# A change to a kernel

A Trainium2 kernel in Tile for eight cores. Each change is traced through the code before it is run; then its result is given, and at the end why.

## The inputs

From the reference program:

~~~python
D_MODEL = 1024
BATCH = 1
SEQ = 512
DEPTH = 2
HEAD_DIM = 64
ROPE_THETA = 10000.0
LN_EPS = 1e-5
A_HEADS = 8
MOBA_BLOCK = 256
MOBA_TOPK = 3
MOBA_Q_CHUNK = 32
B_HEADS = 8
B_KV_HEADS = 2
SWA_WINDOW = 128
C_HEADS = 8
C_NOPE_DIM = 64
C_ROPE_DIM = 32
C_V_DIM = 64
C_KV_LATENT = 128
IDX_HEADS = 8
IDX_DIM = 32
DSA_TOPK = 256
DSA_Q_CHUNK = 128
D_HEADS = 8
SB_Q_BLOCK = 128
MIX_WIDTH = A_HEADS * HEAD_DIM + B_HEADS * HEAD_DIM
EVEN_SIZES = (A_HEADS * HEAD_DIM, A_HEADS * HEAD_DIM, A_HEADS * HEAD_DIM,
              B_HEADS * HEAD_DIM, B_KV_HEADS * HEAD_DIM, B_KV_HEADS * HEAD_DIM, MIX_WIDTH)
ODD_SIZES = (C_HEADS * C_NOPE_DIM, C_HEADS * C_ROPE_DIM, C_KV_LATENT, C_ROPE_DIM,
             IDX_HEADS * IDX_DIM, IDX_DIM, IDX_HEADS,
             D_HEADS * HEAD_DIM, D_HEADS * HEAD_DIM, D_HEADS * HEAD_DIM, MIX_WIDTH)
EVEN_IN = sum(EVEN_SIZES)
ODD_IN = sum(ODD_SIZES)
DEEPNORM_ALPHA = (2 * DEPTH) ** 0.25
DEEPNORM_BETA = (8 * DEPTH) ** -0.25
def setup_float32(seed: int = 0) -> dict:
    key = jax.random.key(0)
    ks = jax.random.split(key, 13)
    n_even = (DEPTH + 1) // 2
    n_odd = DEPTH // 2
    def nrm(k, shape, s):
        return jax.random.normal(k, shape, jnp.float32) * s
    return {
        'x': nrm(ks[0], (BATCH, SEQ, D_MODEL), 1.0),
        'c': nrm(ks[1], (BATCH, D_MODEL), 1.0),
        'w_ada': nrm(ks[2], (DEPTH, D_MODEL, 3 * D_MODEL), 0.1 * D_MODEL ** -0.5),
        'b_ada': nrm(ks[3], (DEPTH, 3 * D_MODEL), 0.01),
        'w_in_even': nrm(ks[4], (n_even, D_MODEL, EVEN_IN), D_MODEL ** -0.5),
        'sink_logits': nrm(ks[5], (n_even, B_HEADS), 1.0),
        'w_in_odd': nrm(ks[6], (n_odd, D_MODEL, ODD_IN), D_MODEL ** -0.5),
        'kv_norm_g': 1.0 + nrm(ks[7], (n_odd, C_KV_LATENT), 0.02),
        'w_uk': nrm(ks[8], (n_odd, C_HEADS, C_KV_LATENT, C_NOPE_DIM), C_KV_LATENT ** -0.5),
        'w_uv': nrm(ks[9], (n_odd, C_HEADS, C_KV_LATENT, C_V_DIM), C_KV_LATENT ** -0.5),
        'w_out': nrm(ks[10], (DEPTH, MIX_WIDTH, D_MODEL), MIX_WIDTH ** -0.5 * DEEPNORM_BETA),
        'ln_g': 1.0 + nrm(ks[11], (DEPTH, D_MODEL), 0.02),
        'ln_b': nrm(ks[12], (DEPTH, D_MODEL), 0.02),
    }
def setup_float32(seed=0):
    import zlib
    import numpy as np
    out = dict(_drawn_inputs(seed))
    spreads = {}
    factors = {'b_ada': 8.0, 'sink_logits': 8.0, 'kv_norm_g': 8.0, 'w_uk': 2.813}
    for name, (base, spread) in spreads.items():
        noise = np.random.default_rng([zlib.crc32(name.encode()), seed]).standard_normal(out[name].shape)
        drawn = base * np.exp(spread * noise) if base else spread * noise
        out[name] = __import__('jax').numpy.asarray(drawn.astype(out[name].dtype))
    for name, factor in factors.items():
        out[name] = (out[name] * factor).astype(out[name].dtype)
    return out
def setup_inputs():
    return {k: jnp.asarray(v).astype(jnp.bfloat16) for k, v in setup_float32(0).items()}
~~~

## The kernel

This version passes the check below. Parts that the changes do not touch are left out, as marked.

~~~python
import ml_dtypes
import numpy as np
import concourse.bass as bass
from concourse import mybir
ACT = mybir.ActivationFunctionType
ALU = mybir.AluOpType
AX = mybir.AxisListType
BF = mybir.dt.bfloat16
FH = mybir.dt.float16
F32 = mybir.dt.float32
CORES = ("core_a", "core_b", "hbm")
ALPHA = 4.0 ** 0.25
EPS = 1e-5
BIG = 1e9
def input_shard_spec():
    return {
        "w_ada": (None, None, CORES),
        "b_ada": (None, CORES),
        "sink_logits": (None, CORES),
    }
def _tables():
    t = {}
# ... lines 23 to 44 left out
    sb = np.where(q >= k, -BIG, 0.0)
# ... lines 46 to 52 left out
    for u in range(4):
        for h in range(8):
            m2[:, u * 8 + h] = (p // 64 + 2 * u == h)
    negsel = np.where(q % 32 == k % 32, -BIG, 0.0)
    t["c1"] = np.concatenate([swap32, sb, negtri, sel, negsel, m2, blk2, blk4], 1)
    cm = []
    for r in range(8):
        cm.append(np.where(pos[None, :] > (32 * r + 256 * (p % 64 // 32) + p % 32)[:, None], -30.0, 0.0))
    t["cm"] = np.concatenate(cm, 0)
    half = p[:, None] // 64
    cols = []
    for i in range(3):
        for c in range(2):
            cols.append(5.0 ** -(i + 1) * (1 + 2 * half + c))
    cols.append(1.0 + half)
    cols.append(np.tile(np.arange(1, 9), (128, 1)))
    t["ks"] = np.concatenate(cols, 1)
    f32 = ("ks", "own32")
    f16 = ("rope64",)
    return {n: a.astype(np.float32 if n in f32 else np.float16 if n in f16 else ml_dtypes.bfloat16) for n, a in t.items()}
def kernel(tc, ins, outs):
    nc = tc.nc
    RG = [list(range(8))]
    tb = {n: nc.inline_tensor(np.ascontiguousarray(a), name="tb_" + n) for n, a in _tables().items()}
    pid = nc.sync.partition_id()
    V, S, T, P = nc.vector, nc.scalar, nc.tensor, nc.gpsimd
    SYNC = mybir.DependencyInfo(mybir.DependencyClass.Sync, mybir.DependencyReason.DATA)
    with (
        tc.sbuf_pool(name="k", bufs=1) as kp,
        tc.sbuf_pool(name="w", bufs=2) as wp,
        tc.psum_pool(name="pm", bufs=4) as pm,
        tc.psum_pool(name="pt", bufs=2) as pt,
        tc.psum_pool(name="po", bufs=1) as po,
        tc.psum_pool(name="pd", bufs=1) as pd,
    ):
        S.preload_act_table_set("natural_log_exp_and_others")
        gates = []
        def dma(out, in_):
            d = nc.sync.dma_start(out=out, in_=in_)
            for g in gates:
                tc.add_manual_dep(d.ins, g.ins.name, SYNC, reason="order of the loads")
            return d
        def gate_loads(*insts):
            gates[:] = list(insts)
        def sb(shape, dt, name, tag=None):
            return kp.tile(shape, dt, name=name, tag=tag or name)
        recv0 = sb([128, 8, 3], F32, "recv0")
        recv0b = sb([128, 8, 3], F32, "recv0b")
        oR0 = sb([128, 8, 64], FH, "oR0")
        hR = [sb([128, 4, 2, 8, 32], FH, "hR%d" % i) for i in range(2)]
        ikR = sb([128, 2, 2, 8, 32], FH, "ikR")
        shR = sb([128, 2, 2, 8, 32], FH, "shR")
        oR1 = sb([64, 8, 64], FH, "oR1")
        yR = [sb([128, 8, 256], BF, "yR%d" % i) for i in range(2)]
        cc_cm = tc.collective(replica_groups=RG, shared_outs=[t[:] for t in (recv0, recv0b, oR0, hR[0], hR[1], ikR, shR, oR1, yR[0], yR[1])], sems=10)
        cc = cc_cm.__enter__()
        def bcast(out, in_, sem, **kw):
            inc = cc.remote_dma_broadcast_einops(out, in_, remote_sem=cc.sems[sem], **kw)
            cc.wait_inc(cc.sems[sem], inc, acquire=[out])
        rows0 = sb([16, 128], BF, "rows0")
        dma(out=rows0[0:8, :], in_=ins["c"][0].rearrange("(k p) -> k p", p=128))
        dma(out=rows0[8:14, :], in_=ins["b_ada"].rearrange("l (j p) -> (l j) p", p=128))
        identt = sb([128, 128], BF, "ident")
        dma(out=identt[:], in_=tb["ident"][:])
        ident = identt[:]
        wadat = sb([128, 2, 8, 384], BF, "wadat", "wada")
        wada = [wadat[:, l] for l in range(2)]
        wav = ins["w_ada"].rearrange("l (k p) d -> l p k d", p=128)
        for i in range(2):
            dma(out=wada[0][:, 4 * i:4 * i + 4, :], in_=wav[0][:, 4 * i:4 * i + 4, :])
        xs = sb([128, 4, 1024], BF, "xs", "xs")
        xv = ins["x"][0].rearrange("(t p) d -> p t d", p=128)
        for hf in range(2):
            dma(out=xs[:, :, 512 * hf:512 * hf + 512], in_=xv[:, :, 512 * hf:512 * hf + 512])
        ones = sb([128, 512], BF, "ones")
        V.memset(ones[:], 1.0)
        mones = sb([128, 128], BF, "mones")
        P.memset(mones[:], -1.0)
        eps = sb([128, 1], F32, "eps")
        V.memset(eps[:], EPS)
        def warm(rhs, n):
            dmy = pd.tile([128, 512], F32, name="dmy", tag="dmy")
            for _ in range(n):
                T.matmul(dmy[:, 0:rhs.shape[1]], lhsT=ones[0:rhs.shape[0], 0:128], rhs=rhs, start=True, stop=True)
        def fill(bank, rhs, n):
            for _ in range(n):
                T.matmul(bank[:, 0:rhs.shape[1]], lhsT=ones[:, 0:128], rhs=rhs, start=True, stop=True)
        def silu_parts(cl, w, nm, p1=128):
            e = wp.tile([128, w], F32, name="e" + nm, tag="e%d" % w)
            S.activation(e[0:p1, :], cl, ACT.Exp, scale=-1.0)
            S.activation(e[0:p1, :], e[0:p1, :], ACT.Ln, bias=1.0)
            s = wp.tile([128, w], FH, name="s" + nm, tag="s%d" % w)
            S.activation(s[0:p1, :], e[0:p1, :], ACT.Exp, scale=-1.0)
            return s
        E = mybir.EngineType
        man = tc.manual_schedule(engines={E.PE, E.DVE, E.Activation, E.Pool})
        man.__enter__()
        warm(ones[:], 6)
        pr0 = pt.tile([128, 16], BF, name="pr0", tag="t")
        T.transpose(pr0[:, 0:14], rows0[0:14, :], ident[0:14, 0:14])
        r0 = sb([128, 14], F32, "r0")
        V.tensor_copy(r0[:], pr0[:, 0:14])
        cl = sb([128, 8], F32, "clc")
        V.tensor_scalar(cl[:], r0[:, 0:8], -40.0, None, ALU.max)
        sg = silu_parts(cl[:], 8, "c")
        cond = sb([128, 8], FH, "cond")
        V.tensor_tensor(cond[:], r0[:, 0:8], sg[:], ALU.mult)
        def ada_send(l, recv, sem):
            ps = pt.tile([128, 4], F32, name="pada", tag="t")
            for j in range(3):
                for k in range(8):
                    T.matmul(ps[:, j:j + 1], lhsT=wada[l][:, k, 128 * j:128 * j + 128], rhs=cond[:, k:k + 1], start=(k == 0), stop=(k == 7))
            pay = sb([128, 3], F32, "adapay%d" % l)
            last = V.tensor_tensor(pay[:], ps[:, 0:3], r0[:, 8 + 3 * l:11 + 3 * l], ALU.add)
            bcast(recv[:], pay[:], sem, repeat="R p f -> S p R f")
            return last
        def ada_mod(l, recv):
            mod = recv[:].rearrange("p a b -> p (a b)")
            sc1 = sb([128, 8], F32, "sc1_%d" % l)
            V.tensor_scalar(sc1[:], mod[:, 8:16], 1.0, None, ALU.add)
            g1 = sb([128, 8], F32, "g1_%d" % l)
            V.tensor_scalar(g1[:], mod[:, 16:24], 1.0, None, ALU.add)
            return mod[:, 0:8], sc1, g1
        warm(ones[:], 5)
        sent0 = ada_send(0, recv0, 0)
        gate_loads(sent0)
        we = ins["w_in_even"][0].rearrange("(k p) d -> p k d", p=128)
        kvg = nc.sync.snap(pid // 4)
        wq = sb([128, 8, 128], BF, "wq")
        wk = sb([128, 8, 128], BF, "wk")
        wv = sb([128, 8, 128], BF, "wv")
        wg = sb([128, 8, 128], BF, "wg")
        dma(out=wq[:, :, 0:64], in_=we[:, :, bass.ds(pid * 64, 64)])
        dma(out=wq[:, :, 64:128], in_=we[:, :, bass.ds(pid * 64 + 1536, 64)])
        dma(out=wk[:, :, 0:64], in_=we[:, :, bass.ds(pid * 64 + 512, 64)])
        dma(out=wk[:, :, 64:128], in_=we[:, :, bass.ds(kvg * 64 + 2048, 64)])
        c0 = sb([128, 384], BF, "c0")
        dma(out=c0[:], in_=tb["c0"][:])
        rope64 = sb([128, 1024], FH, "rope64")
        dma(out=rope64[:], in_=tb["rope64"][:])
        snk = sb([1, 1], BF, "snk")
        dma(out=snk[:], in_=ins["sink_logits"][:, :])
        dma(out=wg[:, :, 0:64], in_=we[:, :, bass.ds(pid * 64 + 2304, 64)])
        dma(out=wg[:, :, 64:128], in_=we[:, :, bass.ds(pid * 64 + 2816, 64)])
        dma(out=wv[:, :, 0:64], in_=we[:, :, bass.ds(pid * 64 + 1024, 64)])
        dma(out=wv[:, :, 64:128], in_=we[:, :, bass.ds(kvg * 64 + 2176, 64)])
        xo = sb([64, 1024], BF, "xo", "xo")
        for a in range(2):
            dma(out=xo[32 * a:32 * a + 32, :], in_=ins["x"][0][bass.ds(pid * 32 + 256 * a, 32), :])
        rows1 = sb([32, 128], BF, "rows1")
        dma(out=rows1[0:8, :], in_=ins["ln_g"][0].rearrange("(k p) -> k p", p=128))
        dma(out=rows1[8:16, :], in_=ins["ln_b"][0].rearrange("(k p) -> k p", p=128))
        dma(out=rows1[16:17, :], in_=ins["kv_norm_g"][:, :])
        dma(out=wada[1], in_=wav[1])
        wi = ins["w_in_odd"][0].rearrange("(k p) d -> p k d", p=128)
        OQN, OQR, OCKV, OCKR, OIQ, OIK, OIW, ODQ, ODK, ODV, OG = np.cumsum([0, 512, 256, 128, 32, 256, 32, 8, 512, 512, 512]).tolist()
        c1 = sb([128, 678], BF, "c1")
        dma(out=c1[:], in_=tb["c1"][:])
        w_ik1 = sb([128, 8, 32], BF, "w_ik1")
        dma(out=w_ik1[:], in_=wi[:, :, OIK:OIK + 32])
        own32 = sb([128, 128], F32, "own32")
# ... lines 214 to 243 left out
        for kk in range(4):
            px = pm.tile([128, 2, 512], BF, name="px", tag="mm")
# ... lines 246 to 255 left out
        for k in range(8):
            px, u = pxs[k // 2], k % 2
            if k in (1, 4, 6):
                S.activation(hT[:, k, :], px[:, u, :], ACT.Identity, bias=sh0[:, k:k + 1], scale=sc0[:, k:k + 1])
            else:
                V.tensor_scalar(hT[:, k, :], px[:, u, :], sc0[:, k:k + 1], sh0[:, k:k + 1], ALU.mult, ALU.add)
        def proj(w, M, rhs_of, name):
            ps = pm.tile([128, 512], F32, name=name, tag="mm")
            for k in range(8):
                T.matmul(ps[0:M, :], lhsT=w[:, k, 0:M], rhs=rhs_of(k), start=(k == 0), stop=(k == 7))
            return ps
        def rope(out, ps, swap, cos, sin, nm):
            raw = wp.tile([128, 512], FH, name="raw" + nm)
            S.copy(raw[:], ps[:])
            sw = pt.tile([128, 512], F32, name="sw" + nm, tag="t")
            T.matmul(sw[:], lhsT=swap, rhs=raw[:], start=True, stop=True)
            t1 = wp.tile([128, 512], FH, name="t1" + nm)
            V.tensor_tensor(t1[:], raw[:], cos, ALU.mult)
            t2 = wp.tile([128, 512], FH, name="t2" + nm)
            V.tensor_tensor(t2[:], sw[:], sin, ALU.mult)
            V.tensor_tensor(out, t1[:], t2[:], ALU.add)
        def gate_silu(ps, nm, p1=128):
            cl = wp.tile([128, 512], FH, name="cl" + nm, tag="clg")
            V.tensor_scalar(cl[0:p1, :], ps[0:p1, :], -40.0, None, ALU.max)
            s = silu_parts(cl[0:p1, :], 512, nm, p1)
            g = sb([128, 512], FH, "gate" + nm)
            V.tensor_tensor(g[0:p1, :], cl[0:p1, :], s[0:p1, :], ALU.mult)
            return g
# ... lines 284 to 287 left out
        def rope_a(ps):
            raw = wp.tile([128, 512], FH, name="rawa")
            S.copy(raw[:], ps[:])
            return raw
        def rope_b(raw):
            sw = pt.tile([128, 512], F32, name="swa", tag="t")
            T.matmul(sw[:], lhsT=swap64, rhs=raw[:], start=True, stop=True)
            return sw
        ropet = sb([128, 4, 512], FH, "ropet", "zc")
        def rope_c(o, raw, sw, i):
            V.tensor_tensor(ropet[:, i, :], raw[:], cos, ALU.mult)
            V.tensor_tensor(ropet[:, i + 1, :], sw[:], sin, ALU.mult)
            V.tensor_tensor(o, ropet[:, i, :], ropet[:, i + 1, :], ALU.add)
# ... lines 301 to 304 left out
        pk = pm.tile([128, 512], F32, name="pk", tag="mm")
# ... lines 306 to 313 left out
        pg = pd.tile([128, 512], F32, name="pg", tag="dmy")
# ... lines 315 to 319 left out
        clg = wp.tile([128, 512], FH, name="cl0", tag="clg")
        V.tensor_scalar(clg[:], pg[:], -40.0, None, ALU.max)
        eg0 = wp.tile([128, 512], F32, name="eg0", tag="e512")
        S.activation(eg0[:], clg[:], ACT.Exp, scale=-1.0)
        psv = pd.tile([128, 4, 128], F32, name="psv", tag="dmy")
        def psv_mm(t):
            for k in range(8):
                T.matmul(psv[:, t, :], lhsT=hT[:, k, 128 * t:128 * t + 128], rhs=wv[:, k, :], start=(k == 0), stop=(k == 7))
        def gated(oT, src, gate, t, p0, p1):
            return V.tensor_tensor(
                oT[p0:p1, 4 * (t % 2):4 * (t % 2) + 4, t // 2, :],
                src.rearrange("p (s b) -> p s b", b=32),
                gate[p0:p1, 128 * t:128 * t + 128].rearrange("p (s b) -> p s b", b=32),
                ALU.mult,
            )
        A = [dict() for _ in range(4)]
        sm_ = sb([128, 8], F32, "sm_")
        def f_S(t):
# ... lines 338 to 343 left out
            sA = d["sA"] = po.tile([128, 512], F32, name="sA1", tag="o") if t == 1 else pm.tile([128, 512], F32, name="sA", tag="mm")
            T.matmul(sA[:, 0:nA], lhsT=qT[0:64, q0:q0 + 128], rhs=kT[0:64, 0:nA], start=True, stop=False)
            T.matmul(sA[:, q0:nA], lhsT=ident, rhs=caus, start=False, stop=True)
            sB = d["sB"] = pt.tile([128, 512], F32, name="sB1", tag="t") if t == 1 else pm.tile([128, 512], F32, name="sB", tag="mm")
            T.matmul(sB[:, nB:nB + 1], lhsT=ones[0:1, 0:128], rhs=snk8[:], start=True, stop=True)
            T.matmul(sB[:, 0:nB], lhsT=qT[64:128, q0:q0 + 128], rhs=kT[64:128, k0:nA], start=True, stop=False)
            if t > 0:
                T.matmul(sB[:, 0:128], lhsT=ident, rhs=prevm, start=False, stop=False)
            T.matmul(sB[:, nB - 128:nB], lhsT=ident, rhs=caus, start=False, stop=True)
        def f_MX(t):
            d = A[t]
            mx = sb([128, 2], F32, "mx%d" % t)
            nb = d["nb"] = sb([128, 2], F32, "nb%d" % t)
            V.tensor_reduce(mx[:, 0:1], d["sA"][:, 0:d["nA"]], AX.X, ALU.max)
            V.tensor_reduce(mx[:, 1:2], d["sB"][:, 0:d["nB"] + 1], AX.X, ALU.max)
            V.tensor_scalar(nb[:], mx[:], -0.125, None, ALU.mult)
        def f_EX(t):
            d = A[t]
            nA, nB, nb = d["nA"], d["nB"], d["nb"]
            pe = d["pe"] = sb([128, nA + nB + 2], FH, "pe%d" % t)
            sm = sm_[:, 2 * t:2 * t + 2]
            S.activation(pe[:, 0:nA], d["sA"][:, 0:nA], ACT.Exp, bias=nb[:, 0:1], scale=0.125, accum_out=sm[:, 0:1])
            S.activation(pe[:, nA:nA + nB + 1], d["sB"][:, 0:nB + 1], ACT.Exp, bias=nb[:, 1:2], scale=0.125, accum_out=sm[:, 1:2])
        def f_TP(t):
            d = A[t]
            pT = d["pT"] = pt.tile([128, 6, 128], FH, name="pT", tag="t")
            for j in range((d["nA"] + d["nB"]) // 128):
                T.transpose(pT[:, j, :], d["pe"][:, 128 * j:128 * j + 128], identh[:])
        def f_EV(t, act=False):
            d = A[t]
            ja, jb = d["nA"] // 128, (d["nA"] + d["nB"]) // 128
            pTs = d["pTs"] = sb([128, jb, 128], FH, "pTs%d" % t)
            (S.copy if act else V.tensor_copy)(pTs[:], d["pT"][:, 0:jb, :])
            d.update(ja=ja, jb=jb)
        def f_PV(t):
            d = A[t]
            ja, jb = d["ja"], d["jb"]
            oo = d["oo"] = pm.tile([128, 2, 64], F32, name="oo", tag="mm")
            for j in range(ja, jb):
                T.matmul(oo[:, 1, :], lhsT=d["pTs"][:, j, :], rhs=vv[:, d["k0"] // 128 + j - ja, 64:128], start=(j == ja), stop=(j == jb - 1))
            for j in range(ja):
                T.matmul(oo[:, 0, :], lhsT=d["pTs"][:, j, :], rhs=vv[:, j, 0:64], start=(j == 0), stop=(j == ja - 1))
        def f_RN(t):
            d = A[t]
            on = d["on"] = sb([128, 2, 64], FH, "on%d" % t)
            V.tensor_tensor(on[:], d["oo"][:], rc[:, 2 * t:2 * t + 2].unsqueeze(2).to_broadcast([128, 2, 64]), ALU.mult)
        def f_TO(t):
            T.transpose(ot[:, t, :], A[t]["on"][:].rearrange("p a b -> p (a b)"), identh[:])
        def f_GT(t):
            return gated(oT0, ot[:, t, :], gate0, t, 0, 128)
# ... lines 394 to 425 left out
        sg0 = wp.tile([128, 512], FH, name="sg0", tag="s512")
        S.activation(sg0[:], eg0[:], ACT.Exp, scale=-1.0)
        ot = po.tile([128, 4, 128], FH, name="ot", tag="o")
        for t in (3, 2, 1, 0):
# ... lines 430 to 457 left out
        pr1 = pt.tile([128, 32], BF, name="pr1", tag="t")
# ... lines 459 to 461 left out
        pxo = pt.tile([128, 8, 64], BF, name="pxo", tag="t")
# ... lines 463 to 478 left out
        for k in range(8):
            if k % 2 == 0:
                yps = pm.tile([128, 2, 64], F32, name="yps", tag="mm")
# ... lines 482 to 484 left out
        st = pt.tile([128, 2, 64], F32, name="st", tag="t")
        for i in range(4):
            c = slice(2 * i, 2 * i + 2)
            for k in range(2 * i, 2 * i + 2):
                V.scalar_tensor_tensor(z32[:, k, :], ypss[i][:, k % 2, :], g0[:, k:k + 1], ax0[:, k, :], ALU.mult, ALU.add)
            (V.tensor_copy if i == 3 else S.copy)(zz[:, c, 0, :], z32[:, c, :])
            S.activation(zz[:, c, 1, :], z32[:, c, :], ACT.Square, scale=1.0 / 16)
            for k in range(2 * i, 2 * i + 2):
                T.matmul(st[:].rearrange("p a b -> p (a b)"), lhsT=lnones[:], rhs=zz[:, k, :, :].rearrange("p a b -> p (a b)"), start=(k == 0), stop=(k == 7))
        warm(wo0[:, 0, 0:512], 14)
        def rstd_of(out, var):
            S.activation(out, var, ACT.Ln, bias=eps[:])
            S.activation(out, out, ACT.Exp, scale=-0.5)
        sh1, sc1, g1 = ada_mod(1, recv0b)
        A1 = sb([128, 8], F32, "A1")
# ... lines 500 to 522 left out
        for k in range(2, 4):
            S.activation(h32[:, k, :], xn[:, k, :], ACT.Identity, bias=B1[:, k:k + 1], scale=A1[:, k:k + 1])
        V.tensor_tensor(h32[:, c1_], h32[:, c1_], varb, ALU.mult)
        V.tensor_tensor(h32[:, c1_], h32[:, c1_], B1[:, c1_].unsqueeze(2).to_broadcast([128, 4, 64]), ALU.add)
# ... lines 527 to 531 left out
        def hr_send(hf):
            bcast(hR[hf][:], hL[:, 4 * hf:4 * hf + 4, :].rearrange("p k (a b) -> p k a b", a=2), 3 + 5 * hf, repeat="R p k a b -> S p k a R b")
# ... lines 534 to 538 left out
        p1 = pm.tile([128, 64], F32, name="p1", tag="mm")
        p2s = [pm.tile([128, 2, 64], F32, name="p2", tag="mm") for _ in range(2)]
        def proj_half(out, lhs_of, hl):
            for k in range(8):
                T.matmul(out, lhsT=lhs_of(k), rhs=hs[hl][:, k, :], start=(hl == 0 and k == 0), stop=(hl == 1 and k == 7))
        def ro_a(ps, n, nm, dt=F32):
            raw = sb([128, n, 64], dt, "raw" + nm)
            S.copy(raw[:], ps)
            return raw
        def ro_b(raw, n, nm, dt=F32):
            sw = pt.tile([128, n, 64], F32, name="sw" + nm, tag="t")
            T.matmul(sw[:].rearrange("p a b -> p (a b)"), lhsT=(swap32f[:] if dt == F32 else swap32), rhs=raw[:].rearrange("p a b -> p (a b)"), start=True, stop=True)
            return sw
        def ro_c1(raw, n, nm, dt=F32):
            t1 = sb([128, n, 64], dt, "t1" + nm)
            V.tensor_tensor(t1[:], raw[:], own32[:, 0:64].unsqueeze(1).to_broadcast([128, n, 64]), ALU.mult)
            return t1
        def ro_c2(t1, sw, n, nm, dt=F32, out=None):
            t2 = sb([128, n, 64], dt, "t2" + nm)
            V.tensor_tensor(t2[:], sw[:], own32[:, 64:128].unsqueeze(1).to_broadcast([128, n, 64]), ALU.mult)
            V.tensor_tensor(t1[:] if out is None else out, t1[:], t2[:], ALU.add)
        def w_iq_of(u):
            return lambda k: w_iq[:, k, u, :, :].rearrange("p d c -> p (d c)")
# ... lines 562 to 586 left out
        piq = pt.tile([64, 8], F32, name="piq", tag="t")
# ... lines 588 to 593 left out
        p1b = pm.tile([128, 2, 64], F32, name="p1b", tag="mm")
# ... lines 595 to 598 left out
        piw = pt.tile([128, 8], F32, name="piw", tag="t")
        T.matmul(piw[:], lhsT=self_[:], rhs=iws[:], start=True, stop=True)
        pcq = pd.tile([128, 6, 64], F32, name="pcq", tag="dmy")
        def cq_r(u):
            for k in range(8):
                T.matmul(pcq[:, 4 + u, :], lhsT=w_cqr[:, k, 128 * u:128 * u + 128], rhs=hL[:, k, :], start=(k == 0), stop=(k == 7))
        def cq_n(u):
            for k in range(8):
                T.matmul(pcq[:, u, :], lhsT=w_cqn[:, k, 128 * u:128 * u + 128], rhs=hL[:, k, :], start=(k == 0), stop=(k == 7))
        psc = po.tile([128, 512], F32, name="psc", tag="o")
        t2q = sb([128, 4, 64], F32, "t2q")
        iqh = sb([128, 4, 64], FH, "iqh")
        def iq_add(i):
            c = slice(2 * i, 2 * i + 2)
            V.tensor_tensor(t2q[:, c], sqs[i][:], own32[:, 64:128].unsqueeze(1).to_broadcast([128, 2, 64]), ALU.mult)
            V.tensor_tensor(tqs[i][:], tqs[i][:], t2q[:, c], ALU.add)
            V.tensor_copy(iqh[64:128, c], tqs[i][64:128])
            for j in range(2):
                S.copy(bd[32 * j:32 * j + 32, c, j, :], tqs[i][32 * j:32 * j + 32])
        def iq_low(i):
            c = slice(2 * i, 2 * i + 2)
            for j in range(2):
                r_ = slice(64 + 32 * j, 96 + 32 * j)
                V.tensor_tensor(bd[r_, c, j, :], tqs[i][r_], iqh[r_, c], ALU.subtract)
# ... lines 623 to 644 left out
        def flat(ap):
            return ap.rearrange("p a r b -> p (a r b)")
# ... lines 647 to 649 left out
        ckrT = flat(shR[:, 1])
        h1 = [flat(hR[k // 4][:, k % 4]) for k in range(8)]
        rls = []
        rlt = sb([128, 8, 512], FH, "rlt", "hT")
        def sc_qk(u):
            pr = pm.tile([128, 512], F32, name="prel", tag="mm")
            T.matmul(pr[:], lhsT=bd[:, u].rearrange("p h q -> p (h q)"), rhs=ikT, start=True, stop=False)
            T.matmul(pr[:], lhsT=bd[0:64, u].rearrange("p h q -> p (h q)"), rhs=ikT2[0:64, :], start=False, stop=True)
            rl, rl2 = rlt[:, u, :], rlt[:, 4 + u, :]
            S.activation(rl, pr[:], ACT.Relu)
            V.scalar_tensor_tensor(rl2, pr[:], 0.0, rl, ALU.max, ALU.subtract)
            rls.append((rl, rl2))
        def sc_hi(u):
            T.matmul(psc[:], lhsT=ssel[:, 0, u, :], rhs=rls[u][0], start=(u == 0), stop=False)
        def sc_lo(u):
            T.matmul(psc[:], lhsT=ssel[:, 1, u, :], rhs=rls[u][0], start=False, stop=False)
        def sc_l2(u):
            T.matmul(psc[:], lhsT=ssel[:, 0, u, :], rhs=rls[u][1], start=False, stop=(u == 3))
        S.activation(sqc[:], p1b[:, 0, :], ACT.Square)
        S.copy(ckv_raw[:], p1b[:, 0, :])
        rr1 = ro_a(p1b[:, 1:2, :], 1, "r", FH)
        for u in range(4):
            sc_qk(u)
        pms = pt.tile([128, 64], F32, name="pms", tag="t")
        T.matmul(pms[:], lhsT=ones[:, 0:128], rhs=sqc[:], start=True, stop=True)
        sr1 = ro_b(rr1, 1, "r", FH)
        sc_hi(0)
# ... lines 677 to 688 left out
        rs = sb([128, 64], F32, "rs")
        S.activation(rs[:], pms[:], ACT.Ln, bias=eps[:], scale=1.0 / 128)
        S.activation(rs[:], rs[:], ACT.Exp, scale=-0.5)
        tr1 = ro_c1(rr1, 1, "r", FH)
        ro_c2(tr1, sr1, 1, "r", FH, pay[:, 3:4, :])
# ... lines 694 to 711 left out
        def late_loads():
            dma(out=w_gc[:], in_=wi[:, :, OG:OG + 512])
            dma(out=wuv[:], in_=ins["w_uv"][0].rearrange("h c d -> c h d"))
            for hf in (1, 0):
                dma(out=wo1[:, 4 * hf:4 * hf + 4, :], in_=w1v[:, 4 * hf:4 * hf + 4, :])
            for hf in range(2):
                dma(out=lng1[64 * hf:64 * hf + 64, :], in_=ins["ln_g"][1:2, 512 * hf:512 * hf + 512].partition_broadcast(64))
                dma(out=lnb1[64 * hf:64 * hf + 64, :], in_=ins["ln_b"][1:2, 512 * hf:512 * hf + 512].partition_broadcast(64))
        late_loads()
        G = {}
        def pe_pd(k0):
            def f():
                if k0 == 0:
                    G["pd"] = pm.tile([128, 512], F32, name="pd", tag="mm")
                for k in range(k0, k0 + 4):
                    T.matmul(G["pd"][:], lhsT=w_d[:, k, :], rhs=h1[k], start=(k == 0), stop=(k == 7))
            return f
        def po_pd():
            dq = G["dq"] = sb([64, 512], FH, "dq")
            dk = G["dk"] = sb([64, 512], FH, "dk")
            S.activation(dq[:], G["pd"][0:64, :], ACT.Copy, scale=0.125)
            S.copy(dk[:], G["pd"][64:128, :])
        def pe_pg(k0, k1):
            def f():
                if k0 == 0:
                    G["pg"] = pm.tile([128, 512], F32, name="pgd", tag="mm")
                for k in range(k0, k1):
                    T.matmul(G["pg"][:], lhsT=w_gdv[:, k, :], rhs=h1[k], start=(k == 0), stop=(k == 7))
            return f
        def po_gs():
            G["dvT"] = sb([128, 512], FH, "dvT")
            S.copy(G["dvT"][:], G["pg"][:])
        def po_pg():
            gS = G["dvT"]
            cl = G["cl"] = wp.tile([128, 512], FH, name="cl1", tag="clg")
            V.tensor_scalar(cl[0:64, :], gS[0:64, :], -40.0, None, ALU.max)
        def pe_dv():
            pdv = G["pdv"] = pt.tile([128, 4, 64], FH, name="pdv", tag="t")
            for t in range(4):
                T.transpose(pdv[:, t, :], G["dvT"][64:128, 128 * t:128 * t + 128], identh[64:128, 64:128])
        def po_dv():
            dv = G["dv"] = sb([128, 4, 64], FH, "dv")
            S.copy(dv[:], G["pdv"][:])
        def po_g_parts():
            e = G["eg"] = wp.tile([128, 512], F32, name="eg1", tag="e512")
            sg = G["sg"] = wp.tile([128, 512], FH, name="sg1", tag="s512")
            cl = G["cl"][0:64, :]
            S.activation(e[0:64, :], cl, ACT.Exp, scale=-1.0)
            yield
            S.activation(e[0:64, :], e[0:64, :], ACT.Ln, bias=1.0)
            yield
            S.activation(sg[0:64, :], e[0:64, :], ACT.Exp, scale=-1.0)
            yield
        def po_gate():
            s_ = G["sg"]
            gD = G["gD"] = sb([64, 512], FH, "gD")
            P.tensor_tensor(gD[:], G["cl"][0:64, :], s_[0:64, :], ALU.mult)
# ... lines 769 to 771 left out
        def pe_z(i):
            def f():
                q0 = 128 * i
                n = 512 - q0
                pz = G["pz%d" % i] = pm.tile([128, 512], F32, name="pz", tag="mm")
                T.matmul(pz[:, 0:n], lhsT=G["dk"][:, q0:q0 + 128], rhs=G["dq"][:, q0:512], start=True, stop=False)
                T.matmul(pz[:, 0:128], lhsT=ident, rhs=sbm, start=False, stop=True)
            return f
        def po_zc(i):
            q0 = 128 * i
            n = 512 - q0
            V.tensor_scalar(zc[:, i, q0:512], G["pz%d" % i][:, 0:n], 40.0, -3000.0, ALU.min, ALU.max)
        def po_ez(i):
            q0 = 128 * i
            n = 512 - q0
            ez = wp.tile([128, 512], F32, name="ez", tag="ez")
            S.activation(ez[:, 0:n], zc[:, i, q0:512], ACT.Exp)
            return ez
        def po_ln(i, ez):
            q0 = 128 * i
            S.activation(sp[:, i, q0:512], ez[:, 0:512 - q0], ACT.Ln, bias=1.0)
        def po_sp(i):
            q0 = 128 * i
            n = 512 - q0
            ez = wp.tile([128, 512], F32, name="ez", tag="e512")
            S.activation(ez[:, 0:n], zc[:, i, q0:512], ACT.Exp)
            S.activation(sp[:, i, q0:512], ez[:, 0:n], ACT.Ln, bias=1.0)
        def pe_a(i):
            q0 = 128 * i
            n = 512 - q0
            if i == 3 or i == 0:
                G["pa%d" % i] = po.tile([128, 512], F32, name="pa", tag="o")
            elif i == 1:
                G["pa1"] = pd.tile([128, 512], F32, name="pa1", tag="dmy")
            pa = G["pa3"][:, 128:384] if i == 2 else G["pa%d" % i][:, 0:n]
            T.matmul(pa, lhsT=ident, rhs=zc[:, i, q0:512], start=True, stop=False)
            T.matmul(pa, lhsT=negtri, rhs=sp[:, i, q0:512], start=False, stop=(i == 3))
            for i2 in range(i + 1, 4):
                T.matmul(pa[:, 128 * i2 - q0:n], lhsT=mones[:], rhs=sp[:, i2, 128 * i2:512], start=False, stop=(i2 == 3))
        def po_a(i):
            n = {2: 384, 1: 384, 0: 512}[i]
            o = {2: 0, 1: 384, 0: 768}[i]
            S.activation(aT[:, o:o + n], G["pa%d" % (3 if i == 2 else i)][:, 0:n], ACT.Exp)
        def pe_pv():
            pod = G["pod"] = pd.tile([64, 512], F32, name="pod", tag="dmy")
            for i in range(4):
                q0 = 128 * i
                a0 = (768, 384, 128, 0)[i]
                T.matmul(pod[:, q0:512], lhsT=G["dv"][:, i, :], rhs=aT[:, a0:a0 + 512 - q0], start=(i == 0), stop=(i == 3), skip_group_check=True)
        def po_pv():
            oT1 = sb([64, 8, 2, 32], FH, "oT1")
            V.tensor_tensor(oT1[:].rearrange("p s a b -> p a s b"), G["pod"][:].rearrange("p (a s b) -> p a s b", a=2, s=8), G["gD"][:].rearrange("p (a s b) -> p a s b", a=2, s=8), ALU.mult)
            bcast(oR1[:], oT1[:].rearrange("p s a b -> p s (a b)"), 6, rearrange="R p S f -> S p R f")
        def pe_puk():
            pukT = G["pukT"] = pt.tile([128, 4, 128], BF, name="pukT", tag="t")
            for u in range(4):
                T.transpose(pukT[:, u, :], wuk[:, 2 * u:2 * u + 2, :].rearrange("p h d -> p (h d)"), ident)
        def po_puk():
            wukT = G["wukT"] = sb([128, 4, 128], BF, "wukT")
            S.copy(wukT[:], G["pukT"][:])
        def pe_ql():
            G["pql"] = []
            for e in range(2):
                pql = pm.tile([128, 4, 64], F32, name="pql", tag="mm")
                G["pql"].append(pql)
                for u in range(4):
                    T.matmul(pql[:, u, :], lhsT=G["wukT"][64 * e:64 * e + 64, u, :], rhs=qn[64 * e:64 * e + 64, u, :], start=True, stop=True)
        def po_tc():
            G["tc"] = sb([128, 2, 64], FH, "t1c")
            P.tensor_tensor(G["tc"][:], G["rc"][:], own32[:, 0:64].unsqueeze(1).to_broadcast([128, 2, 64]), ALU.mult)
        def po_ql1():
            ql = G["ql"] = sb([128, 2, 8, 32], FH, "ql")
            for e in range(2):
                S.copy(ql[:].rearrange("p a (u e) b -> p a u e b", e=2)[:, :, :, e], G["pql"][e][:].rearrange("p u (a b) -> p a u b", a=2))
        def po_ql2():
            t2 = sb([128, 2, 64], FH, "t2c")
            V.tensor_tensor(t2[:], G["sc"][:], own32[:, 64:128].unsqueeze(1).to_broadcast([128, 2, 64]), ALU.mult)
            rc = sb([128, 2, 64], FH, "rqc")
            P.tensor_tensor(rc[:], G["tc"][:], t2[:], ALU.add)
            bdr = G["bdr"] = sb([128, 2, 2, 4, 32], FH, "bdr")
            for ht in range(2):
                P.tensor_tensor(
                    bdr[:, ht],
                    rc[:, ht, :].rearrange("p (a b) -> p a b", a=2).unsqueeze(2).to_broadcast([128, 2, 4, 32]),
                    blk4.unsqueeze(1).unsqueeze(3).to_broadcast([128, 2, 4, 32]),
                    ALU.mult,
                )
        def pe_kt():
            pkt = G["pkt"] = pt.tile([128, 4, 128], FH, name="pkt", tag="t")
            for j in range(4):
                T.transpose(pkt[:, j, :], ckvT[:, 128 * j:128 * j + 128], identh[:])
        def po_kt():
            ckt = G["ckt"] = sb([128, 4, 128], FH, "ckt")
            S.copy(ckt[:], G["pkt"][:])
        def pe_g(a, b):
            if a == 0:
                G["pgc"] = pd.tile([128, 256], F32, name="pgc", tag="dmy")
            for u in range(a, b):
                for k in range(8):
                    T.matmul(G["pgc"][:, 64 * u:64 * u + 64], lhsT=w_gc[:, k, 128 * u:128 * u + 128], rhs=hL[:, k, :], start=(k == 0), stop=(k == 7))
        def po_g1():
            G["clc"] = sb([128, 256], FH, "clgc")
            V.tensor_scalar(G["clc"][:], G["pgc"][:], -40.0, None, ALU.max)
        def po_gc_parts():
            e = wp.tile([128, 256], F32, name="egc", tag="e256")
            S.activation(e[:], G["clc"][:], ACT.Exp, scale=-1.0)
            yield
            S.activation(e[:], e[:], ACT.Ln, bias=1.0)
            yield
            sg = G["sgc"] = wp.tile([128, 256], FH, name="sgc", tag="s256")
            S.activation(sg[:], e[:], ACT.Exp, scale=-1.0)
            yield
        def po_g2():
            sgc = G["sgc"]
            gC = G["gC"] = sb([128, 4, 64], FH, "gC")
            P.tensor_tensor(gC[:].rearrange("p a b -> p (a b)"), G["clc"][:], sgc[:], ALU.mult)
        def pe_xg(name, src):
            for k in range(8):
                hf = 64 * (k // 4)
                cs = slice(128 * (k % 4), 128 * (k % 4) + 128)
                T.matmul(G[name][hf:hf + 64, cs], lhsT=src[:, k, :], rhs=ident, start=True, stop=True)
        def pe_gr():
            G["pgr"] = pm.tile([128, 512], F32, name="pgr", tag="mm")
            pe_xg("pgr", gbc)
        def po_gr():
            G["gr"] = sb([128, 512], F32, "gr", "rope64")
            S.activation(G["gr"][:], G["pgr"][:], ACT.Identity, bias=1.0)
        def pe_x():
            G["pxr"] = pm.tile([128, 512], F32, name="pxr", tag="mm")
            pe_xg("pxr", x1)
        csc = 96.0 ** -0.5
        tiles = []
        def pe_s(a, ht):
            def f():
                n = 256 * (a + 1)
                ps = pm.tile([128, 512], F32, name="sC", tag="mm")[:, 0:n]
                T.matmul(ps, lhsT=G["ql"][:, a, 4 * ht:4 * ht + 4, :].rearrange("p h b -> p (h b)"), rhs=ckvT[:, 0:n], start=True, stop=False, skip_group_check=True)
                T.matmul(ps, lhsT=G["bdr"][:, ht, a].rearrange("p h b -> p (h b)"), rhs=ckrT[:, 0:n], start=False, stop=False, skip_group_check=True)
                tiles.append(dict(a=a, ht=ht, n=n, ps=ps))
            return f
        mn = sb([128, 1], F32, "mn")
# ... lines 913 to 940 left out
        V.tensor_scalar(thr[:], ks[:, 0:2], lo[:, 0:1], None, ALU.add)
        S.activation(u32[:], u32[:], ACT.Identity, scale=inv)
        P.tensor_tensor(u32[:], u32[:], cm[:], ALU.add)
        dl = sb([128, 1], F32, "dl")
        S.activation(dl[:], lo[:, 0:1], ACT.Abs)
        S.activation(dl[:], dl[:], ACT.Identity, bias=1.0)
        def r0():
            G["sc"] = ro_b(G["rc"], 2, "c", FH)
            pe_pg(5, 8)()
            pe_z(0)()
            pe_z(1)()
        def r1():
            for u in range(4):
                cq_n(u)
            pe_z(2)()
            pe_z(3)()
        def r2():
            fb = pt.tile([128, 512], F32, name="fb", tag="t")
            pe_kt()
            fill(fb, h1[0], 2)
            pe_dv()
            pe_g(0, 2)
            pe_ql()
        def r3():
            pe_g(2, 4)
            pe_s(1, 0)()
            pe_s(0, 0)()
        def r4():
            G["fb"] = pt.tile([128, 512], F32, name="fb", tag="t")
            pe_s(1, 1)()
            pe_s(0, 1)()
            fill(G["fb"], h1[0], 2)
        def d0():
            po_ql2()
            po_gs()
        def d1():
            po_zc(0)
            po_sp(0)
            S.copy(qn[:], pcq[:, 0:4, :])
        def d2():
            po_pg()
            gp = G["gp"] = po_g_parts()
            po_zc(1)
            e1 = po_ez(1)
            po_ql1()
            po_ln(1, e1)
            po_dv()
            po_kt()
        def d3():
            po_zc(2)
            po_zc(3)
            e2, e3 = po_ez(2), po_ez(3)
            po_ln(2, e2)
            po_ln(3, e3)
        def d4():
            po_g1()
        pns = po.tile([128, 8], F32, name="pns", tag="o")
        pes, dvs = (r0, r1, r2, r3, r4), (d0, d1, d2, d3, d4)
        for i in range(5):
            if i < 3:
                for c in range(2):
                    V.tensor_scalar(junk[:], u16[:], thr[:, c:c + 1], None, ALU.is_ge, ALU.add, accum_out=cnt[:, c:c + 1])
                nc_ = 2
            else:
                V.tensor_scalar(junk[:], u32[:], thr[:, 0:1], None, ALU.is_ge, ALU.add, accum_out=cnt[:, 0:1])
                nc_ = 1
            V.tensor_scalar(cge[:, 0:nc_], cnt[:, 0:nc_], 127.5, None, ALU.is_ge)
            pn = pns[:, i:i + 1]
            for c in range(nc_):
                T.matmul(pn, lhsT=sel, rhs=cge[:, c:c + 1], start=(c == 0), stop=(c == nc_ - 1))
            step = 5.0 ** -(i + 1) if i < 3 else wst[:, i - 3:i - 2]
            if i == 1:
                V.tensor_scalar(wst[:, 0:1], dl[:], 2.0 ** -10 / 3, 0.008 / 3, ALU.mult, ALU.add)
                V.tensor_scalar(wst[:, 1:2], wst[:, 0:1], 1.0 / 3, None, ALU.mult)
            if i < 2:
                V.tensor_scalar(pre[:], ks[:, 2 * i + 2:2 * i + 4], lo[:, i:i + 1], None, ALU.add)
            elif i == 2:
                V.scalar_tensor_tensor(lo[:, 2:3], dl[:], -(2.0 ** -11), lo[:, 2:3], ALU.mult, ALU.add)
                V.scalar_tensor_tensor(pre[:, 0:1], ks[:, 6:7], wst[:, 0:1], lo[:, 2:3], ALU.mult, ALU.add)
            elif i == 3:
                V.scalar_tensor_tensor(pre[:, 0:1], ks[:, 6:7], wst[:, 1:2], lo[:, 3:4], ALU.mult, ALU.add)
            else:
                V.tensor_scalar(pre[:, 0:1], lo[:, 4:5], wst[:, 1:2], None, ALU.add)
            w_ = 2 if i < 2 else 1
            pes[i]()
            dvs[i]()
            V.scalar_tensor_tensor(thr[:, 0:w_], pn.to_broadcast([128, w_]), step, pre[:, 0:w_], ALU.mult, ALU.add)
            V.scalar_tensor_tensor(lo[:, i + 1:i + 2], pn, step, lo[:, i:i + 1], ALU.mult, ALU.add)
        nhi = sb([128, 1], F32, "nhi")
        V.tensor_scalar(nhi[:], thr[:, 0:1], -1.0, None, ALU.mult)
        cs_ = sb([128, 1], F32, "cs")
        lo1 = sb([128, 1], F32, "lo1")
        P.tensor_scalar(lo1[:], lo[:, 5:6], 1.0, None, ALU.add)
        junk2 = sb([128, 512], FH, "junk2")
        S.activation(junk2[:], u32[:], ACT.Sign, bias=nhi[:], accum_out=cs_[:])
        rk = sb([128, 1], F32, "rk")
        P.tensor_scalar(rk[:], cs_[:], -0.5, -128.0, ALU.mult, ALU.add)
        w32 = sb([128, 512], F32, "w32")
        V.scalar_tensor_tensor(w32[:], u32[:], thr[:, 0:1], u32[:], ALU.is_lt, ALU.add)
        m8 = sb([128, 8], F32, "m8")
        V.max(out=m8[:], in_=w32[:])
        pe_a(3)
        pe_a(2)
        next(G["gp"])
        po_a(2)
        pe_a(1)
        next(G["gp"])
        po_a(1)
        next(G["gp"])
        po_gate()
        j8 = sb([128, 8], F32, "j8")
        tv = sb([128, 1], F32, "tv")
        V.scalar_tensor_tensor(j8[:], ks[:, 7:15], rk[:], m8[:], ALU.is_equal, ALU.mult, accum_out=tv[:])
        V.tensor_tensor(tv[:], tv[:], lo1[:], ALU.max)
        uns = sb([64, 512], BF, "uns")
        V.tensor_scalar(uns[:], u32[0:64, :], 1.0, tv[0:64, :], ALU.add, ALU.is_lt)
        ckt = G["ckt"]
        def g_mask(d):
            a = d["a"]
            T.matmul(d["ps"], lhsT=negsel[32 * a:32 * a + 32, :], rhs=uns[32 * a:32 * a + 32, 0:d["n"]], start=False, stop=True, skip_group_check=True)
        nbC = sb([128, 4], F32, "nbC")
        smC = sb([128, 4], F32, "smC")
        rcC = sb([128, 4], F32, "rcC")
        mxC = sb([128, 4], F32, "mxC")
        def col(d, t):
            i = 2 * d["a"] + d["ht"]
            return t[:, i:i + 1]
        def g_max(d):
            V.tensor_reduce(col(d, mxC), d["ps"], AX.X, ALU.max)
        def g_nb(d):
            V.tensor_scalar(col(d, nbC), col(d, mxC), -csc, None, ALU.mult)
        def g_exp(d):
            i = 2 * d["a"] + d["ht"]
            d["pe"] = sb([128, 512], FH, "peC%d" % i)
            S.activation(d["pe"][:, 0:d["n"]], d["ps"], ACT.Exp, bias=col(d, nbC), scale=csc, accum_out=col(d, smC))
        def g_rc(d):
            V.reciprocal(col(d, rcC), col(d, smC))
        def g_dg(d):
            d["dg"] = sb([128, 128], FH, "dgC%d" % (2 * d["a"] + d["ht"]), "dgC%d" % d["a"])
            V.tensor_scalar(d["dg"][:], identh[:], col(d, rcC), None, ALU.mult)
        def g_tp(d):
            d["pT"] = pt.tile([128, 4, 128], F32, name="pTC", tag="t")
            for j in range(d["n"] // 128):
                T.matmul(d["pT"][:, j, :], lhsT=d["pe"][:, 128 * j:128 * j + 128], rhs=d["dg"][:], start=True, stop=True)
        def g_ev(d, eng):
            nb_ = d["n"] // 128
            d["pTs"] = sb([128, 4, 128], FH, "pTsC%d" % (2 * d["a"] + d["ht"]), (None, "gate0", None, "dvT")[2 * d["a"] + d["ht"]])
            (S.copy if eng is S else V.tensor_copy)(d["pTs"][:, 0:nb_, :], d["pT"][:, 0:nb_, :])
        def g_pv(d):
            nb_ = d["n"] // 128
            out = pol[:, d["a"], 4 * d["ht"]:4 * d["ht"] + 4, :].rearrange("p h b -> p (h b)")
            for j in range(nb_):
                T.matmul(out, lhsT=ckt[:, j, :], rhs=d["pTs"][:, j, :], start=(j == 0), stop=(j == nb_ - 1))
        t0, t1, t2, t3 = tiles
        pols = []
        def g_pol():
            pols.append(pm.tile([128, 2, 4, 32], F32, name="pol", tag="mm"))
        def g_pv(d):
            nb_ = d["n"] // 128
            out = pols[d["ht"]][:, d["a"]].rearrange("p h b -> p (h b)")
            for j in range(nb_):
                T.matmul(out, lhsT=ckt[:, j, :], rhs=d["pTs"][:, j, :], start=(j == 0), stop=(j == nb_ - 1))
        ol = sb([128, 8, 2, 32], FH, "ol")
        oC = sb([128, 4, 64], FH, "oC")
        def g_ol(ht):
            V.tensor_copy(ol[:, 4 * ht:4 * ht + 4].rearrange("p h a b -> p a h b"), pols[ht][:])
        def g_uv(ht):
            for h in range(4 * ht, 4 * ht + 4):
                p0 = 64 * (h % 2)
                T.matmul(puv[p0:p0 + 64, h // 2, :], lhsT=wuv[:, h, :], rhs=ol[:, h].rearrange("p a b -> p (a b)"), start=True, stop=True)
        def g_oc(ht):
            c = slice(2 * ht, 2 * ht + 2)
            V.tensor_tensor(oC[:, c], puv[:, c], G["gC"][:, c], ALU.mult)
        def g_py(us, lhs, first=False, last=False):
            for hf in range(2):
                for u in us:
                    T.matmul(py[64 * hf:64 * hf + 64, :], lhsT=lhs[:, u % 4, :], rhs=wo1[:, u, 512 * hf:512 * hf + 512], start=(first and u == us[0]), stop=(last and u == us[-1]), skip_group_check=True)
        for d in tiles:
            g_mask(d)
        pe_a(0)
        po_a(0)
        oR1p = sb([128, 4, 64], FH, "oR1p")
        oR1v = oR1[:].rearrange("p (u e) f -> p u e f", e=2)
        fill(G["fb"], h1[0], 2)
        pe_pv()
        fill(G["fb"], h1[0], 3)
        g_max(t0)
        g_max(t1)
        g_nb(t0)
        g_exp(t0)
        g_max(t2)
        g_nb(t1)
        g_exp(t1)
        g_max(t3)
        g_nb(t2)
        g_exp(t2)
        g_nb(t3)
        g_exp(t3)
        g_rc(t0)
        g_rc(t1)
        g_dg(t0)
        g_tp(t0)
        g_dg(t1)
        g_tp(t1)
        po_pv()
        pu = po.tile([128, 512], F32, name="puv", tag="o")
        puv = pu[:, 0:256].rearrange("p (u f) -> p u f", u=4)
        g_ev(t0, S)
        g_ev(t1, S)
        gcp = po_gc_parts()
        next(gcp)
        fill(pu, h1[0], 1)
        g_pol()
        pe_x()
        pe_gr()
        g_rc(t2)
        g_rc(t3)
        g_dg(t2)
        g_tp(t2)
        g_dg(t3)
        g_pv(t0)
        g_tp(t3)
        g_ev(t2, V)
        g_pv(t1)
        S.copy(oR1p[0:64], oR1v[:, :, 0, :])
        P.tensor_copy(oR1p[64:128], oR1v[:, :, 1, :])
        next(gcp)
        g_ev(t3, S)
        next(gcp)
        po_g2()
        po_gr()
        py = pd.tile([128, 512], F32, name="py", tag="dmy")
        g_py((4, 5), oR1p, first=True)
        g_ol(0)
        g_pol()
        g_pv(t2)
        g_pv(t3)
        g_uv(0)
        g_py((6, 7), oR1p)
        g_ol(1)
        g_oc(0)
        g_uv(1)
        g_oc(1)
        g_py((0, 1), oC)
        g_py((2, 3), oC, last=True)
        z1 = sb([128, 512], F32, "z1", "h32")
        s2 = sb([128, 2], F32, "s2")
        sq1_ = sb([128, 512], F32, "sq1", "zz")
        V.tensor_tensor(z1[:], py[:], G["gr"][:], ALU.mult)
        V.scalar_tensor_tensor(z1[:], G["pxr"][:], ALPHA, z1[:], ALU.mult, ALU.add, accum_out=s2[:, 0:1])
        S.activation(sq1_[:], z1[:], ACT.Square, accum_out=s2[:, 1:2])
        pst = pt.tile([128, 2], F32, name="pst", tag="t")
        T.matmul(pst[:], lhsT=pairm[:], rhs=s2[:], start=True, stop=True)
        ms = sb([128, 2], F32, "ms")
        v1 = sb([128, 1], F32, "v1")
        S.activation(v1[:], pst[:, 0:1], ACT.Square, scale=1.0 / 1024)
        V.tensor_scalar(ms[:, 1:2], pst[:, 1:2], 1.0 / 1024, EPS, ALU.mult, ALU.add)
        V.tensor_scalar(ms[:, 0:1], pst[:, 0:1], 1.0 / 1024, None, ALU.mult)
        S.activation(v1[:], v1[:], ACT.Ln, bias=ms[:, 1:2], scale=-1.0)
        S.activation(v1[:], v1[:], ACT.Exp, scale=-0.5)
        V.scalar_tensor_tensor(z1[:], z1[:], ms[:, 0:1], lng1[:], ALU.subtract, ALU.mult)
        yo = sb([128, 512], BF, "yo")
        for i in range(2):
            c = slice(256 * i, 256 * i + 256)
            V.scalar_tensor_tensor(yo[:, c], z1[:, c], v1[:], lnb1[:, c], ALU.mult, ALU.add)
            bcast(yR[i][:], yo[:, c], 7 + 2 * i, repeat="R p f -> S p R f")
        man.__exit__(None, None, None)
        cc_cm.__exit__(None, None, None)
        for i in range(2):
            for hf in range(2):
                for a in range(2):
                    p0 = 64 * hf + 32 * a
                    f0 = 512 * hf + 256 * i
                    nc.sync.dma_start(out=outs[0][0][256 * a:256 * a + 256, f0:f0 + 256].rearrange("(r b) f -> b r f", b=32), in_=yR[i][p0:p0 + 32, :, :])
~~~

## The check

Each version is built for the chip and then run in the instruction-level simulator with its race detector on. The run must end, and the outputs must be finite and agree with the reference within bounds. A version can fail by a data race, a semaphore race, a deadlock, NaN or inf, wrong values, a read of memory that it has not written, or a refusal by the build. The simulator fills memory that was never written with NaN and refuses most reads of bytes that still belong to an earlier tile. Tile gives a tile its slot at its first write; tiles of one tag take their slots in the order in which the code first writes them, while other ready work may be reordered; a deadlock over slots is found when the kernel is built.

## Change 1, to the kernel above

~~~diff
--- before.py
+++ after.py
@@ -130,6 +130,9 @@
         P.memset(mones[:], -1.0)
         eps = sb([128, 1], F32, "eps")
         V.memset(eps[:], EPS)
+        eps2 = sb([128, 2], F32, "eps2")
+        P.memset(eps2[:, 0:1], 0.0)
+        P.memset(eps2[:, 1:2], EPS)
         def warm(rhs, n):
             dmy = pd.tile([128, 512], F32, name="dmy", tag="dmy")
             for _ in range(n):
@@ -1093,6 +1096,7 @@
                 T.matmul(out, lhsT=ckt[:, j, :], rhs=d["pTs"][:, j, :], start=(j == 0), stop=(j == nb_ - 1))
         t0, t1, t2, t3 = tiles
         pols = []
+        puvs = {}
         def g_pol():
             pols.append(pm.tile([128, 2, 4, 32], F32, name="pol", tag="mm"))
         def g_pv(d):
@@ -1105,12 +1109,13 @@
         def g_ol(ht):
             V.tensor_copy(ol[:, 4 * ht:4 * ht + 4].rearrange("p h a b -> p a h b"), pols[ht][:])
         def g_uv(ht):
+            puv = puvs[ht] = puv0 if ht == 0 else pm.tile([128, 4, 64], F32, name="puv1", tag="mm")
             for h in range(4 * ht, 4 * ht + 4):
                 p0 = 64 * (h % 2)
                 T.matmul(puv[p0:p0 + 64, h // 2, :], lhsT=wuv[:, h, :], rhs=ol[:, h].rearrange("p a b -> p (a b)"), start=True, stop=True)
         def g_oc(ht):
             c = slice(2 * ht, 2 * ht + 2)
-            V.tensor_tensor(oC[:, c], puv[:, c], G["gC"][:, c], ALU.mult)
+            V.tensor_tensor(oC[:, c], puvs[ht][:, c], G["gC"][:, c], ALU.mult)
         def g_py(us, lhs, first=False, last=False):
             for hf in range(2):
                 for u in us:
@@ -1118,16 +1123,16 @@
         for d in tiles:
             g_mask(d)
         pe_a(0)
-        po_a(0)
         oR1p = sb([128, 4, 64], FH, "oR1p")
         oR1v = oR1[:].rearrange("p (u e) f -> p u e f", e=2)
         fill(G["fb"], h1[0], 2)
-        pe_pv()
-        fill(G["fb"], h1[0], 3)
         g_max(t0)
         g_max(t1)
         g_nb(t0)
         g_exp(t0)
+        po_a(0)
+        pe_pv()
+        fill(G["fb"], h1[0], 3)
         g_max(t2)
         g_nb(t1)
         g_exp(t1)
@@ -1142,9 +1147,11 @@
         g_tp(t0)
         g_dg(t1)
         g_tp(t1)
+        g_rc(t2)
+        g_dg(t2)
         po_pv()
         pu = po.tile([128, 512], F32, name="puv", tag="o")
-        puv = pu[:, 0:256].rearrange("p (u f) -> p u f", u=4)
+        puv0 = pu[:, 0:256].rearrange("p (u f) -> p u f", u=4)
         g_ev(t0, S)
         g_ev(t1, S)
         gcp = po_gc_parts()
@@ -1152,31 +1159,28 @@
         fill(pu, h1[0], 1)
         g_pol()
         pe_x()
+        g_tp(t2)
+        g_rc(t3)
+        g_dg(t3)
         pe_gr()
-        g_rc(t2)
-        g_rc(t3)
-        g_dg(t2)
-        g_tp(t2)
-        g_dg(t3)
         g_pv(t0)
+        g_pv(t1)
         g_tp(t3)
         g_ev(t2, V)
-        g_pv(t1)
+        next(gcp)
         S.copy(oR1p[0:64], oR1v[:, :, 0, :])
         P.tensor_copy(oR1p[64:128], oR1v[:, :, 1, :])
-        next(gcp)
         g_ev(t3, S)
         next(gcp)
         po_g2()
         po_gr()
         py = pd.tile([128, 512], F32, name="py", tag="dmy")
-        g_py((4, 5), oR1p, first=True)
         g_ol(0)
         g_pol()
+        g_uv(0)
         g_pv(t2)
         g_pv(t3)
-        g_uv(0)
-        g_py((6, 7), oR1p)
+        g_py((4, 5, 6, 7), oR1p, first=True)
         g_ol(1)
         g_oc(0)
         g_uv(1)
@@ -1193,9 +1197,8 @@
         T.matmul(pst[:], lhsT=pairm[:], rhs=s2[:], start=True, stop=True)
         ms = sb([128, 2], F32, "ms")
         v1 = sb([128, 1], F32, "v1")
-        S.activation(v1[:], pst[:, 0:1], ACT.Square, scale=1.0 / 1024)
-        V.tensor_scalar(ms[:, 1:2], pst[:, 1:2], 1.0 / 1024, EPS, ALU.mult, ALU.add)
-        V.tensor_scalar(ms[:, 0:1], pst[:, 0:1], 1.0 / 1024, None, ALU.mult)
+        V.scalar_tensor_tensor(ms[:], pst[:], 1.0 / 1024, eps2[:], ALU.mult, ALU.add)
+        S.activation(v1[:], ms[:, 0:1], ACT.Square)
         S.activation(v1[:], v1[:], ACT.Ln, bias=ms[:, 1:2], scale=-1.0)
         S.activation(v1[:], v1[:], ACT.Exp, scale=-0.5)
         V.scalar_tensor_tensor(z1[:], z1[:], ms[:, 0:1], lng1[:], ALU.subtract, ALU.mult)
~~~

### Trace

1. The hunks, in the diff's order.
   - Hunk 1 adds `eps2`, an F32 [128, 2] tile in `kp`, filled by two Pool memsets.
   - Hunk 2 adds the dict `puvs`.
   - Hunk 3 makes `g_uv` pick `puv0` for `ht == 0` and a new `pm` tile `puv1` (tag "mm") for `ht == 1`; `g_oc` reads `puvs[ht]`.
   - Hunk 4 moves `po_a(0)`, `pe_pv()` and the three-trip fill after `g_exp(t0)`.
   - Hunk 5 moves `g_rc(t2)` and `g_dg(t2)` ahead of `po_pv()` and renames the view to `puv0`.
   - Hunk 6 moves `g_tp(t2)`, `g_rc(t3)`, `g_dg(t3)`, `g_pv(t1)`, one `next(gcp)`, `g_uv(0)`, and merges two `g_py` calls.
   - Hunk 7 replaces three statistics instructions by one VectorE instruction and an ACT Square over `ms[:, 0:1]`.

2. Hunk 1. `P.memset(eps2[:, 0:1], 0.0)` and `P.memset(eps2[:, 1:2], EPS)` cover both columns on all 128 partitions. Both stand before `man.__enter__()`, and Tile orders them ahead of the only reader, the last hunk's VectorE instruction. The target is SBUF, which Pool may write. The growth is 8 bytes per partition before padding.

3. Names. Does `puv` inside `g_uv` clash with the old outer `puv`? The chained assignment makes it local. `puv0` is bound at `puv0 = pu[:, 0:256].rearrange(...)`, which runs before `g_uv(0)`. `puvs[0]` is set in `g_uv(0)` before `g_oc(0)`, and `puvs[1]` in `g_uv(1)` before `g_oc(1)`. No other printed line reads the old name.

4. Are all bytes that `g_oc(1)` reads written in `puv1`? `g_uv(1)` runs h = 4..7: h=4 writes partitions 0-63 of index 2, h=5 partitions 64-127 of index 2, h=6 and h=7 the same halves of index 3. `g_oc(1)` takes `c = slice(2, 4)`, exactly those. Indices 0 and 1 of `puv1` stay unwritten and unread. For ht 0, h = 0..3 fill indices 0 and 1 of `pu`, and `g_oc(0)` reads `slice(0, 2)`. Each of these matmuls is a complete single group; a later start clears bits and not data, as the Trainium skill's page "PSUM — Partial Sum Buffer" states, so h=6 leaves h=4's result intact.

5. "mm" slots (four). `pe_s` ran as (1,0), (0,0), (1,1), (0,1), so t0..t3 hold all four. Their last readers are the `g_exp` calls, all earlier in the text. The next first writes are `pxr` (pe_x), `pgr` (pe_gr), `pol` 0 (g_pv(t0)), `pol` 1 (g_pv(t2)), which fill four slots. `puv1` is the fifth, first written in `g_uv(1)`. Is a slot free by then? `pgr` is last read by `po_gr()` on ACT and `pol` 0 by `g_ol(0)` on DVE, and both precede `g_uv(1)`. `po_gr` waits on PE only for `pe_gr`, and on ACT it follows `g_ev(t3, S)`, which waits for `g_tp(t3)`; both PE blocks precede `g_uv(1)`. No cycle closes.

6. Hunk 4, with engine order fixed by `manual_schedule`.
   - ACT now runs `g_exp(t0)`, `po_a(0)`, `g_exp(t1)`, and so on.
   - PE runs the four `g_mask`, `pe_a(0)`, two fills, `pe_pv`, three fills.
   - `pe_pv` waits for `po_a(0)`, hence for `g_exp(t0)`, `g_nb(t0)`, `g_max(t1)` and `g_max(t0)`; these need only masks that PE has already issued.
   - `pod` in "dmy" follows `pa1`, whose reader `po_a(1)` is earlier.
   - `pa0` in "o" follows `pa3`, last read by `po_a(2)`. `pu` follows `pa0`, last read by `po_a(0)`, before `fill(pu, h1[0], 1)`.
   The move delays `pe_pv` but leaves every producer before its reader.

7. `dg` tags: t0 and t2 share "dgC1", t1 and t3 share "dgC0", one slot each. `g_dg(t2)` now stands before `po_pv()` on DVE and waits for `g_tp(t0)`. Can PE be waiting for DVE beyond it? `g_tp(t0)` needs `g_dg(t0)`, `pe` of t0 and a "t" slot. PE before it waits only for `po_a(0)`. Nothing there needs `po_pv`. `g_rc(t2)` needs `g_exp(t2)`, whose `g_nb(t2)` is earlier on DVE. `g_dg(t3)` waits for `g_tp(t1)`, also earlier.

8. "t" slots (two). `G["fb"]` holds one until its last fill on PE. `pTC` of t0 takes the other, freed by `po_dv` or `po_kt` in `d2`; t1 takes the slot after `fb`. `g_tp(t2)`, now between `pe_x` and `pe_gr`, waits for `g_ev(t0, S)`; `g_tp(t3)` waits for `g_ev(t1, S)`. On ACT both evictions follow `g_exp(t3)` directly and need only `g_tp(t0)` and `g_tp(t1)`. `pst` reuses a slot after `g_ev(t2, V)` or `g_ev(t3, S)`.

9. `pTs` slots: t2 uses "dvT" and t3 uses "gate0". `dvT` was last read by `pe_dv` and `po_pg`, far earlier; `gate0` by `gated` in the first layer. The moved blocks do not bring a write ahead of those reads.

10. Middle of hunk 6. PE order is `g_pv(t0)`, `g_pv(t1)`, `g_tp(t3)`, `g_uv(0)`, `g_pv(t2)`, `g_pv(t3)`, `g_py`. `g_ol(0)` reads both halves of `pols[0]`, written by t0 (a=1) and t1 (a=0) before it. `g_uv(0)` waits for `g_ol(0)`; DVE before that waits at `g_ev(t2, V)` for `g_tp(t2)`, already passed on PE. The second `g_pol()` still precedes `g_pv(t2)`, so `pols[1]` exists.

11. Does `gcp` yield as often as needed? Three `next` calls meet three yields: Exp, Ln, then the Exp that sets `G["sgc"]`. The third still precedes `po_g2()`. Moving the Ln before `S.copy(oR1p[0:64], ...)` touches only `e`.

12. Cross-core wait. ACT waits for `oR1` in `S.copy`. Each core sends from `po_pv`, whose inputs depend only on ACT work before that copy (`po_a(0)`) and on `G["gD"]` from Pool's earlier `po_gate`. Semaphore index 6 and the destination are unchanged. Every core can send before it blocks.

13. `g_py((4, 5, 6, 7), oR1p, first=True)`: start is set at u = 4 only, for each `hf`; `u % 4` gives 0..3 and `wo1` rows 4..7. The (0,1) and (2,3) calls add, with stop at u = 3. `hf` 0 and 1 write partitions 0-63 and 64-127, different quadrants, so one start does not clear the other's bits. `py` follows `pod`, read by `po_pv` earlier. The sum has the same terms.

14. Hunk 7. `ms[:, 0]` = sum/1024 + 0 and `ms[:, 1]` = sumsq/1024 + EPS. The instruction has a single PSUM input, `pst`, within the limit of one tensor input from PSUM in the same skill page; `eps2` is SBUF and the [128, 2] shapes agree. Square of `ms[:, 0:1]` equals the old square of `pst[:, 0:1]/1024`, and Ln with scale -1 and that bias is unchanged. ACT's read of `ms` is a cross-engine dependency that Tile tracks.

15. Weighing. No added access lacks a writer, and each new slot wait is met by work earlier on the other engines. The riskiest new access is `puv1` as a fifth "mm" tile; `po_gr()` and `g_ol(0)` close it by freeing `pgr` and `pol` 0 before `g_uv(1)`. The omitted lines hold nothing that the diff relies on newly. The forecast is a pass, with a small remaining doubt over slots.

Verdict before the run: it passes the check (chance of passing: 92 in 100).

### Result

The version passed the check.

## Why change 1 passed

A near version read memory that it had not written, or went out of bounds:

~~~text
concourse.bass_interp.WorkerFailure: Worker process crashed during simulation: 1 (exit code 1), 3 (exit code 1), 5 (exit code 1), 6 (exit code 1), 7 (exit code 1), 8 (exit code 1)
Worker 1 raised RuntimeError: Attempt to read data for sbuf tensor aT_1034 (id: 147) accessed memory that's potentially conflicting with
- rlt_958 (line 98, id: 131)
(The other workers' errors are in this exception's `raised`, and on stderr.)
~~~

From that version to this one:

~~~diff
--- before.py
+++ after.py
@@ -1127,6 +1127,4 @@
         oR1v = oR1[:].rearrange("p (u e) f -> p u e f", e=2)
         fill(G["fb"], h1[0], 2)
-        pe_pv()
-        fill(G["fb"], h1[0], 3)
         g_max(t0)
         g_max(t1)
@@ -1134,4 +1132,6 @@
         g_exp(t0)
         po_a(0)
+        pe_pv()
+        fill(G["fb"], h1[0], 3)
         g_max(t2)
         g_nb(t1)
~~~

The change moves `po_a(0)` behind `g_exp(t0)`, and `pe_pv()` must stay behind it. At i = 0, `pe_pv` takes `a0 = 768` and reads `aT[:, 768:1280]`. Only `po_a(0)` writes those columns (o = 768, n = 512); `po_a(2)` fills 0:384 and `po_a(1)` 384:768. This version writes `po_a(0)` and then `pe_pv()`, so Tile sees a read after a write and makes TensorE wait for ScalarE's Exp.

The near version left `pe_pv()` above `g_max(t0)`, before `po_a(0)`. Tile takes dependencies in the order the code is written, so nothing made that read wait for the later write. The message names the pair: the read of `aT` met bytes that "potentially" conflict with `rlt`. The columns are not named; 768:1280 are likely. The allocation of `aT` is left out, so its sharing of `rlt`'s slot (tag "hT") comes from the message.

The rule follows from that order: a producer must be written above its reader. Moving `pe_pv()` and its fill below `po_a(0)` is the whole difference between the two versions. On a chip the near version would likely multiply old `rlt` bytes into `pod`; not run.

The trace in hindsight. Step 6 decided it: "`pe_pv` waits for `po_a(0)`", which holds because the call is now written after it; the step did not name the columns 768:1280 or the earlier tenant `rlt`.

Step 7 is false in "PE before it waits only for `po_a(0)`". The `g_mask` matmuls also wait for `uns` from VectorE, and `pe_pv` also reads the columns that `po_a(2)` and `po_a(1)` write. Those producers all stand earlier, so the conclusion survives.

Step 15 ranked `puv1` as riskiest; the build settles the slot doubt of steps 5 and 8. Its "The omitted lines hold nothing" went beyond the print, since `aT`'s allocation is left out.

To carry over. When a change moves a producing call past other work, check that every call reading its columns is still written after it, column range by column range, since Tile gives a read no wait on a write that the code places later.
